# A change to a kernel

A Trainium2 kernel in raw Bass. Each change is traced through the code before it is run; then its result is given, and at the end why.

## The inputs

From the reference program:

~~~python
D_MODEL = 1024
BATCH = 1
SEQ = 1024
DEPTH = 2
DEC_BATCH = 8
DEC_SEQ = 1
PAST_LEN = 2048
PAGE_SIZE = 128
HEAD_DIM = 64
CONV_WIDTH = 256
CONV_K = 3
MLA_HEADS = 8
Q_RANK = 256
KV_RANK = 128
QK_NOPE = 64
QK_ROPE = 32
V_DIM = 64
ROPE_THETA = 10000.0
Q_BLOCK = 128
MLSTM_HEADS = 4
MLSTM_DH = 64
MLSTM_WIDTH = MLSTM_HEADS * MLSTM_DH
MLSTM_CHUNK = 64
MIX_WIDTH = CONV_WIDTH + MLA_HEADS * V_DIM + MLSTM_WIDTH
N_MIX_HEADS = MIX_WIDTH // HEAD_DIM
N_IN = 3 * CONV_WIDTH + Q_RANK + KV_RANK + QK_ROPE + 4 * MLSTM_WIDTH + 2 * MLSTM_HEADS
N_GROUPS = 4
EXPERTS_PER_GROUP = 8
N_EXPERTS = N_GROUPS * EXPERTS_PER_GROUP
TOP_K = 2
D_EXPERT = 256
MOE_BLOCK = 128
D_PLE = 256
DN_ALPHA = (2 * DEPTH) ** 0.25
DN_BETA = (8 * DEPTH) ** -0.25
LN_EPS = 1e-5
RMS_EPS = 1e-6
kernel_name = "hymba_conv_mla_mlstm_hmoe_step"
~~~

The reference program's inputs, by name, type and shape:

~~~text
x_prompt: float32 [1, 1024, 1024]
x_sample: float32 [8, 1, 1024]
cache_ckv: float32 [2, 160, 128, 128]
cache_krope: float32 [2, 160, 128, 32]
state_conv: float32 [2, 8, 2, 256]
state_mlstm_C: float32 [2, 8, 4, 64, 64]
state_mlstm_n: float32 [2, 8, 4, 64]
state_mlstm_m: float32 [2, 8, 4]
page_table: int32 [8, 16]
p_prompt: float32 [2, 1, 1024, 256]
p_sample: float32 [2, 8, 1, 256]
ln0_g: float32 [1024]
ln0_b: float32 [1024]
w_in: float32 [2, 1024, 2216]
conv_w: float32 [2, 3, 256]
q_norm_g: float32 [2, 256]
w_uq: float32 [2, 256, 768]
kv_norm_g: float32 [2, 128]
w_ukv: float32 [2, 128, 1024]
mlstm_gate_b: float32 [2, 8]
mix_norm_g: float32 [2, 1024]
w_out: float32 [2, 1024, 1024]
ln1_g: float32 [2, 1024]
ln1_b: float32 [2, 1024]
w_group: float32 [2, 1024, 4]
b_group: float32 [2, 4]
w_expert: float32 [2, 1024, 32]
b_expert: float32 [2, 32]
e_gate: float32 [2, 32, 1024, 256]
e_up: float32 [2, 32, 1024, 256]
e_down: float32 [2, 32, 256, 1024]
w_pe: float32 [2, 256, 1024]
w_pg: float32 [2, 1024, 1024]
ln2_g: float32 [2, 1024]
ln2_b: float32 [2, 1024]
~~~

## The kernel

This version passes the check below. Parts that the changes do not touch are left out, as marked.

~~~python
from contextlib import ExitStack, nullcontext
import concourse.bass as bass
from concourse import mybir
F32 = mybir.dt.float32
I32 = mybir.dt.int32
ALU = mybir.AluOpType
ACT = mybir.ActivationFunctionType
AX = mybir.AxisListType
ds = bass.ds
P = 128
D = 1024
KC = D // P
SEQ, DECB, PAST = 1024, 8, 2048
DEPTH = 2
TP = SEQ // P
NT = TP + 1
# ... lines 17 to 28 left out
NE, NG, EPG, DE = 32, 4, 8, 256
DPLE = 256
ALPHA = (2 * DEPTH) ** 0.25
LN_EPS, RMS_EPS = 1e-5, 1e-6
# ... lines 33 to 42 stand in the diff
    with eng.Fori(0, tiles // 2) as r:
        for slot in range(2):
            yield 2 * r + slot, slot, r
    if tiles % 2:
        yield tiles - 1, 0, tiles // 2
class Steps:
    def __init__(self, eng, sem, turn, steps):
        self.eng, self.sem, self.base, self.steps, self.n = eng, sem, turn * steps, steps, 0
# ... lines 51 to 55 left out
    def end(self):
        assert self.n == self.steps, (self.n, self.steps)
class Phase:
# ... lines 59 to 65 left out
    def fresh(self, name):
        self.made[name] = self.made.get(name, 0) + 1
        return name if self.made[name] == 1 else f"{name}_{self.made[name]}"
    def sb(self, name, shape, dt=F32):
        return self.ctx.enter_context(self.nc.sbuf_tensor(self.fresh(name), shape, dt))
    def ps(self, name, shape, dt=F32):
        return self.ctx.enter_context(self.nc.psum_tensor(self.fresh(name), shape, dt))
    def sem(self, name):
        s = self.ctx.enter_context(self.nc.semaphore(self.fresh(name)))
        self.sems.append(s.num)
        return s
# ... lines 77 to 104 left out
class PagedCache:
# ... lines 106 to 108 left out
        self.nc, self.ph = ph.nc, ph
# ... lines 110 to 113 left out
    def part(self, count):
# ... lines 115 to 120 left out
        (ckv, _), n = self.place(page)
        return ckv[:, n, :]
    def kr(self, page, count):
        (_, kr), n = self.place(page)
        return kr[:, n:n + count, :].rearrange("k o n -> k (o n)")
    def load(self, eng, d, layer, first, count, phase, sem=None):
        n_phys = d["cache_ckv"].shape[1]
        for p0 in range(first, first + count, 4):
            _, pages = self.nc.values_load_multi_w_load_instructions(self.table[0:1, p0:p0 + 4], engines=[eng.engine], min_val=0, max_val=n_phys - 1)
            for p, page in enumerate(pages, p0):
                eng.dma_start(self.ckv(p), d["cache_ckv"][layer, ds(page, 1)].rearrange("g k n -> (g k) n")).then_inc(sem or self.pages_loaded[phase], 16)
                eng.dma_start(self.kr(p, 1), d["cache_krope"][layer, ds(page, 1)].rearrange("g k n -> (g k) n")).then_inc(sem or self.pages_loaded[phase], 16)
# ... lines 133 to 158 left out
def stream_project_prepare(nc, d, layer, ident, cache, first):
    w_tok, row = d["sb_weight"], d["sb_row"]
    entry = layer == 0
    LAST = NT - 1
    with Phase(nc) as ph:
# ... lines 164 to 264 left out
        with nc.Block() as block:
            @block.sync
            def _(sp):
# ... lines 268 to 278 left out
                for buf, which in ((g, "g"), (b, "b")):
                    src = d[f"ln0_{which}"].partition_broadcast(P) if entry else row_of_layer(d[f"ln2_{which}"], layer - 1)
                    sp.dma_start(buf[:, :], src).then_inc(gains, 16)
# ... lines 282 to 293 left out
                for src, dst in ((of_layer(d["w_uq"], layer).rearrange("(k p) n -> p k n", k=2), wuq[:, :, :]),
# ... lines 295 to 298 left out
                    sp.dma_start(dst, src).then_inc(mp_loaded, 16)
                for src, dst in ((row_of_layer(d["mlstm_gate_b"], layer), gbias[:, :]), (d["c_headrow"], headrow[:, :, :]), (d["c_causalT"], maskT[:, :])):
                    sp.dma_start(dst, src).then_inc(ml_loaded, 16)
                sp.dma_start(cache.table[:, :], d["page_table"]).then_inc(cache.table_loaded, 16)
                sp.wait_ge(cache.table_loaded, 16)
                for t in range(NT + 1):
# ... lines 305 to 324 left out
                    if t < TP:
                        sp.wait_ge(z_ready, NZ * t + 2)
                        sp.dma_start(d["Z"][ds(PAD + t * P, P), 0:C_Q], z[:, t % 2, 0:C_Q]).then_inc(z_stored[t % 2], 16)
# ... lines 328 to 333 left out
                    if is_chunk(u):
# ... lines 335 to 337 left out
                        sp.dma_start(decays[:, :, :].rearrange("p h n -> p (h n)"),
                                     d["DECAY"].rearrange("(o h) n -> o (h n)", o=1).broadcast_to([P, NH * P])).then_inc(a_spread, 16)
# ... lines 340 to 365 left out
            def _(pool):
                if entry:
# ... lines 368 to 372 left out
                    for r in range(0, XROWS, P):
# ... lines 374 to 377 left out
                        if r >= REST:
                            pool.dma_start(d["YR"][r:r + n], zero[0:n, :]).then_inc(zero_stored, 16)
                    pool.wait_ge(zero_stored, 16 * (2 + -(-XROWS // P) + -(-(XROWS - REST) // P)))
                    return
                pool.wait_ge(d["sw"]["last_rows"], 16 * layer)
# ... lines 383 to 394 left out
            def _(pe):
# ... lines 396 to 525 left out
                def part(t, pos):
# ... lines 527 to 575 left out
            def _(dve):
                TT, TS, STT = dve.tensor_tensor, dve.tensor_scalar, dve.scalar_tensor_tensor
                ln, no, ro = Steps(dve, ln_steps, 0, 0), Steps(dve, n_steps, 0, 0), Steps(dve, r_steps, 0, 0)
                ga, rw, co = Steps(dve, g_steps, 0, 0), Steps(dve, row_steps, 0, 0), Steps(dve, c_steps, 0, 0)
                def sum_and_variance(t):
# ... lines 581 to 593 left out
                    TS(ve[:, k:k + 1], mv[:, k, 1:2], LN_EPS, None, ALU.add).then_inc(var_ready, 1)
# ... lines 595 to 608 left out
                def mean_squares(u):
                    dve.wait_ge(squares, 2 * u + 2)
                    TS(ms[:, 0:1], ss[:, 0:1], 1.0 / QR, RMS_EPS, ALU.mult, ALU.add).then_inc(ms_ready, 1)
                    TS(ms[:, 1:2], ss[:, 1:2], 1.0 / KVR, RMS_EPS, ALU.mult, ALU.add).then_inc(ms_ready, 1)
# ... lines 613 to 638 left out
                def gate_sums(u):
                    one, c1, rec = fw[:, 2], fw[:, 4], fw[:, 3]
                    dve.wait_ge(g_exp, u + 1)
                    TS(one, fw[:, 1], 1.0, None, ALU.add).then_inc(g_sum, 1)
# ... lines 643 to 649 left out
                def gate_logs(u):
# ... lines 651 to 655 left out
                    STT(fg, fg, 0.0, c1, ALU.min, ALU.subtract).then_inc(gate_ready, 1)
                def latents_out(u):
                    dve.wait_ge(lat_done, u + 1)
                    dve.tensor_copy(cT[:, :, :], f[1][:, 0:3 * P].rearrange("p (c n) -> p c n", c=3)).then_inc(cT_out, 1)
                    if u < LAST:
                        if u:
                            dve.wait_ge(k_stored, 16 * u)
                        dve.tensor_copy(kT[NOPE:QK, :, :], f[1][NOPE:QK, 3 * P:4 * P].unsqueeze(1).broadcast_to([ROPE, H, P])).then_inc(kr_out, 1)
                def gate_rows(u):
# ... lines 665 to 672 left out
                    TT(a[:, :], bs[:, :], m[:, s, :], ALU.subtract).then_inc(a_ready, 1)
# ... lines 674 to 677 left out
                    TS(w1[:, :], a[:, :], before, None, ALU.add).then_inc(w_ready, 1)
                    TS(w2[:, :], ib[:, :], a[:, P - 1:P], None, ALU.add).then_inc(w_ready, 1)
# ... lines 680 to 683 left out
                def columns_out(u):
# ... lines 685 to 689 left out
                    STT(vw[:, :, :], vx[:, :, :], DH ** -0.5, cols[:, 2 * NH:3 * NH].unsqueeze(2).broadcast_to([P, NH, VX]), ALU.mult, ALU.mult).then_inc(vw_ready, 1)
                def decay(u):
                    dve.wait_ge(a_spread, 16 * (u + 1))
                    TT(e[:, :, :], decays[:, :, :], maskT[:, :].unsqueeze(1).broadcast_to([P, NH, P]), ALU.add).then_inc(e_out, 1)
# ... lines 694 to 719 left out
                def combined(u):
                    wi, em = cols[:, 0:NH], cols[:, 3 * NH:4 * NH]
                    of_head = lambda ap: ap[:, 0:NH * VX].rearrange("p (h n) -> p h n", h=NH)
                    TT(num[:, :, :], of_head(f[5]), wi.unsqueeze(2).broadcast_to([P, NH, VX]), ALU.mult).then_inc(inter_out, 1)
# ... lines 724 to 799 left out
            def _(act):
# ... lines 801 to 920 left out
AT_UNITS = [(j, s, qb) for j in range(PAIRS) for turn in AT_ORDERS[j] for s in range(2) for qb in turn]
# ... lines 922 to 925 left out
        for n, (_, s, qb) in enumerate(AT_UNITS):
# ... lines 927 to 930 left out
def attention(nc, d, layer, ident, cache, sample, first):
    units, turned = AT_UNITS, TurnedGroups()
    finished = lambda n: 0 <= n < len(units) and units[n][1] == 1
    order = {n: i for i, n in enumerate(n for n in range(len(units)) if finished(n))}
    with Phase(nc) as ph:
# ... lines 936 to 966 left out
        with nc.Block() as block:
            @block.sync
            def _(sp):
# ... lines 970 to 987 left out
            def _(pe):
# ... lines 989 to 1010 left out
                def weighted(n):
                    j, _, qb = units[n]
# ... lines 1013 to 1017 left out
                    if order[n]:
                        pe.wait_ge(oT_ready, order[n])
                    if order[n] >= 2:
                        pe.wait_ge(y_ready, order[n] // 2 * 2)
                    for kb in range(qb + 1):
                        for g in range(4):
                            part = slice(32 * g, 32 * g + 32)
# ... lines 1025 to 1027 left out
                def output_turned(n):
                    pe.wait_ge(oT_ready, order[n] // 2 * 2 + 2)
                    pe.transpose(op[:, 2 + order[n] % 2, :], oT[:, order[n] % 2, :], ident[:, :]).then_inc(y_turned, 1)
# ... lines 1031 to 1043 left out
            def _(dve):
# ... lines 1045 to 1062 left out
                def normalised(n):
                    j, _, qb = units[n]
                    if qb == AT_ORDERS[j][0][0] and j >= 2:
                        dve.wait_ge(y_stored[j % 2], 16 * (j // 2))
                    dve.wait_ge(y_turned, order[n] // 2 * 2 + 2)
                    dve.tensor_tensor(y[:, j % 2, qb, :].rearrange("p (s n) -> p s n", s=2), op[:, 2 + order[n] % 2, :].rearrange("p (s n) -> p s n", s=2),
                                      inv[:, n // 4 % 2, small(n), :].unsqueeze(2).broadcast_to([P, 2, VD]), ALU.mult).then_inc(y_ready, 1)
# ... lines 1070 to 1083 left out
            def _(act):
                def exponentials(n):
                    _, s, qb = units[n]
# ... lines 1087 to 1096 left out
                def output_out(n):
                    act.wait_ge(o_done, order[n] + 1)
                    act.activation(oT[:, order[n] % 2, :], op[:, order[n] % 2, :], ACT.Copy).then_inc(oT_ready, 1)
                def pair_stored(j):
                    act.wait_ge(y_ready, 8 * (j + 1))
                    act.dma_start(d["Y"][0:SEQ, CONVW + 2 * j * VD:CONVW + (2 * j + 2) * VD].rearrange("(b p) n -> p b n", p=P),
                                  y[:, j % 2]).then_inc(y_stored[j % 2] if j < PAIRS - 1 else d["sw"]["last_pair"], 16)
# ... lines 1104 to 1118 left out
            def _(pool):
# ... lines 1120 to 1123 left out
                def load(t):
                    s = t % 2
                    for k in range(3):
                        pool.dma_start(cch2[:, s, k, :], d["Z"][ds(t * P + k, P), C_CC:C_CC + 2 * CONVW]).then_inc(cv_in[s], 16)
                    pool.dma_start(cb2[:, s, :], d["Z"][ds(PAD + t * P, P), C_CB:C_CB + CONVW]).then_inc(cv_in[s], 16)
# ... lines 1129 to 1141 left out
                pool.dma_start(cwr[:, :, :].rearrange("p k n -> p (k n)"),
                               d["conv_w"].rearrange("l k n -> l (k n)")[ds(layer, 1), :].broadcast_to([P, 3 * CONVW])).then_inc(cv_w, 16)
# ... lines 1144 to 1175 left out
class StepInputs:
# ... lines 1177 to 1183 left out
    def load(self, eng, d, layer):
        z = d["Z"][PAD + SEQ:PAD + SEQ + DECB]
        for c0, w, src in ((G_Q, DH, z[:, C_MQ:C_MQ + MW].rearrange("b (h n) -> b h n", h=NH)),
# ... lines 1187 to 1193 left out
            eng.dma_start(self.g[:, c0:c0 + w], src).then_inc(self.loaded, 16)
# ... lines 1195 to 1200 left out
WGU_B, WD_B = 2 * KC * DE * 4, 2 * D * 4
SLOT_B = WGU_B + WD_B
ROW_B = D * 4
R_HT = 0
R_WPG = R_HT + NT * ROW_B
# ... lines 1206 to 1212 left out
R_SQ = R_B1 + ROW_B
# ... lines 1214 to 1223 left out
class OutputInputs:
    def __init__(self, nc, ph):
        place = Place(nc, FIXED_TOP - R_END)
        self.place = place
# ... lines 1228 to 1233 left out
    def load_weights(self, eng, d, layer, buf, src, loaded):
        eng.dma_start(buf[:, :, :].rearrange("p k n -> p (k n)"), of_layer(d[src], layer).rearrange("(p k) n -> p (k n)", k=KC)).then_inc(loaded, 16)
# ... lines 1236 to 1274 left out
def sample_attention(nc, d, layer, ident, cache, step, sample, out, first):
# ... lines 1276 to 1279 left out
    place = {r: n for n, r in enumerate(SA_ROUNDS)}
    with Phase(nc) as ph:
        S = ph.sb("sa_S", [P, 2, SK])
# ... lines 1283 to 1293 left out
        on = ph.sb("sa_on", [P, 2, KVR])
# ... lines 1295 to 1311 left out
        with nc.Block() as block:
            @block.sync
            def _(sp):
                step.load(sp, d, layer)
                sp.wait_ge(d["sw"]["last_pair"], 16 * (layer + 1))
                out.load_first(sp, d, layer)
                sp.wait_ge(att_ready, 1)
                sp.dma_start(d["Y"][SEQ:SEQ + DECB, CONVW:CONVW + H * VD], att[:, :]).then_inc(d["sw"]["sample_heads"], 16)
            @block.gpsimd
            def _(pool):
                pool.memset(S[:, :, PAST + DECB:], 0.0).then_inc(S_padded, 1)
            @block.tensor
            def _(pe):
                def turned(r):
                    kind, i = SA_ROUNDS[r]
                    g, n = divmod(i, 4)
                    for j in range(4):
                        if r:
                            pe.wait_ge((out_dve, out_act)[j % 2], (3 if j % 2 == 0 else 2) * (r - 1) + j // 2 + 1)
                        for c in range(4):
                            if kind == "T":
                                src = cache.ckv((4 * g + j) * PAGES + 4 * n + c)
                            else:
                                src = S[:, i, (4 * j + c) * P:(4 * j + c + 1) * P]
# ... lines 1336 to 1363 left out
                def weighted(g):
# ... lines 1365 to 1369 left out
                    for k in range(NCH):
                        for j in range(4):
                            src = cn[:, :] if k == PAGES else cache.ckv((4 * g + j) * PAGES + k)
# ... lines 1373 to 1387 left out
                pe.wait_ge(d["sw"]["late_pages"], 32 * cache.LATE * (layer + 1))
                turned(0)
                pe.wait_ge(q_ready, 2)
                for b in range(DECB):
                    g, j = divmod(b, 4)
                    at = 256 + g * DECB
# ... lines 1394 to 1418 left out
            def _(dve):
# ... lines 1420 to 1462 left out
                dve.sem_inc(q_ready, 1)
# ... lines 1464 to 1467 left out
                dve.sem_inc(q_ready, 1)
# ... lines 1469 to 1502 left out
            def _(act):
# ... lines 1504 to 1542 left out
NR = NG + NE
class Place:
    def __init__(self, nc, base):
        self.nc, self.base = nc, base
    def at(self, name, offset, shape, dt=F32):
        return self.nc.alloc_sbuf_tensor_at(name, shape, dt, offset=self.base + offset)
# ... lines 1549 to 1559 stand in the diff
            for i in range(SLOTS):
                with eng.If(SLOTS * r + i < used):
                    yield SLOTS * r + i
def mix_route_experts(nc, d, layer, ident, step, out):
    w_tok, dx = d["sb_weight"], d["sb_row"]
    wout, mixg, y, g1, y_loaded = out.wout, out.mixg, out.y, out.g1, out.y_loaded
    place = out.place
    with Phase(nc) as ph:
# ... lines 1568 to 1580 left out
        idx = ph.sb("ro_idx", [P, NE])
        idxm = ph.sb("ro_idxm", [P, EPG])
        valid = ph.sb("ro_valid", [P, NT])
        before = ph.sb("ro_before", [P, P])
        ones = ph.sb("ro_ones", [P, P])
        part = ph.sb("ro_part", [P, 1])
# ... lines 1587 to 1595 left out
        big = ph.sb("ro_big", [P, NT, NE])
        OH = ph.sb("ro_OH", [P, 2, NT, NE])
        OS = ph.sb("ro_OS", [P, NT, NE])
        pre = ph.sb("ro_pre", [P, NT, NE])
        rank = ph.sb("ro_rank", [P, NT, NE])
        cnt = ph.sb("ro_cnt", [P, NE])
        cnti = ph.sb("ro_cnti", [P, NE], I32)
        nb = ph.sb("ro_nb", [P, NE])
        one = ph.sb("ro_one", [P, NE])
        incl = ph.sb("ro_incl", [P, NE])
# ... lines 1606 to 1611 stand in the diff
        tabf = ph.sb("ro_tabf", [P, 4])
        tabp = ph.sb("ro_tab", [P, 4], I32)
        tab = ph.sb("ex_tab", [1, 4 * P], I32)
# ... lines 1615 to 1620 left out
        assert nc.sbuf_base <= place.base, (nc.sbuf_base, place.base)
        hT = place.at("op_hT", R_HT, [P, NT, KC, P])
        wpg = place.at("op_wpg", R_WPG, [P, KC, D])
        wpe = place.at("op_wpe", R_WPE, [P, 2, D])
        pT = place.at("op_pT", R_PT, [P, 2, 2, P])
        pp = place.at("op_p", R_PP, [P, 2, DPLE])
        sig = place.at("op_sig", R_SIG, [P, 2, D])
# ... lines 1628 to 1633 stand in the diff
        slot_at = (R_WOUT, R_WOUT + SLOT_B, R_HT, R_WPG + 2048, R_WOUT - SLOT_B)
        wgu = [place.at(f"ex_wgu{s}", o, [P, 2, KC, DE]) for s, o in enumerate(slot_at)]
        wd = [place.at(f"ex_wd{s}", o + WGU_B, [P, 2, D]) for s, o in enumerate(slot_at)]
        xe = h1[:, 0:XSLOTS, :]
        xT = place.at("ex_xT", R_HT + SLOT_B, [P, 2, KC, P])
        sil = place.at("ex_sil", R_HT + SLOT_B + 2 * ROW_B, [P, 2, DE])
        he = place.at("ex_h", R_HT + SLOT_B + 2 * ROW_B + 2048, [P, 2, DE])
        heT = place.at("ex_hT", R_WPG, [P, 2, 2, P])
        ye = place.at("ex_y", R_WPG + 2048 + SLOT_B, [P, 2, D])
        assert slot_at[1] + SLOT_B <= R_END
        assert R_HT + SLOT_B + 2 * ROW_B + 4096 <= R_WPG and R_WPG + 2048 + SLOT_B + 2 * ROW_B <= slot_at[4]
# ... lines 1645 to 1652 left out
        tpe, gu, htp, yp = (four(0), four(1)), (pair(2), pair(3)), (bank[4], bank[5]), (bank[6], bank[7])
# ... lines 1654 to 1658 left out
        x_ready, var_ready, xd_done, h1_ready = (ph.sem(n) for n in ("x_ready", "var_ready", "xd_done", "h1_ready"))
        th_done, th_dve, th_act, l_done, fold_steps, lT_ready, lb_done, l_ready = (
            ph.sem(n) for n in ("th_done", "th_dve", "th_act", "l_done", "fold_steps", "lT_ready", "lb_done", "l_ready"))
        pt_done, pT_ready, g_done, e_done = (ph.sem(n) for n in ("pt_done", "pT_ready", "g_done", "e_done"))
        sig_done, mul_done, base_ready = (ph.sem(n) for n in ("sig_done", "mul_done", "base_ready"))
# ... lines 1664 to 1669 stand in the diff
        y_all_done, tp_done, xT_dve, gu_done = (ph.sem(n) for n in ("y_all_done", "tp_done", "xT_dve", "gu_done"))
        sil_done, h_ready, ht_done, hT_ready, y_done = (ph.sem(n) for n in ("sil_done", "h_ready", "ht_done", "hT_ready", "y_done"))
        y_dve, rest_ended, last_rows = ph.sem("y_dve"), ph.sem("rest_ended"), d["sw"]["last_rows"]
        rest_free, rest_in, rest_tp, rest_xT, rest_gu, rest_sil, rest_h = (
            ph.sem(n) for n in ("rest_free", "rest_in", "rest_tp", "rest_xT", "rest_gu", "rest_sil", "rest_h"))
        rest_ht, rest_hT, rest_y, rest_out, rest_stored = (ph.sem(n) for n in ("rest_ht", "rest_hT", "rest_y", "rest_out", "rest_stored"))
        scattered = d["sw"]["scattered"]
# ... lines 1677 to 1683 stand in the diff
                def load_x(t):
                    sp.dma_start(h1[:, t, :], d["y_all"][rows(t)]).then_inc(x_loaded[t % 2], 16)
                load_x(0)
                sp.wait_ge(d["sw"]["sample_heads"], 16 * (layer + 1))
                sp.dma_start(b1[:, :], row_of_layer(d["ln1_b"], layer)).then_inc(c_loaded, 16)
                for buf, src in ((rb[:, :], row_of_layer(d["b_route"], layer)),
                                 (wr[:, :, :].rearrange("p k n -> p (k n)"), of_layer(d["w_route"], layer).rearrange("(p k) n -> p (k n)", k=KC))):
                    sp.dma_start(buf, src).then_inc(r_loaded, 16)
                load_x(1)
                for t in range(NT - 2):
# ... lines 1694 to 1706 left out
                    if t == 2:
                        for buf, src in ((wpe[:, :, :].rearrange("p k n -> p (k n)"), of_layer(d["w_pe"], layer).rearrange("(p k) n -> p (k n)", k=2)),
                                         (idx[:, :], d["c_idx"]), (valid[:, :], d["c_valid"]), (before[:, :], d["c_before"]), (part[:, :], d["c_part"])):
                            sp.dma_start(buf, src).then_inc(r_loaded, 16)
# ... lines 1711 to 1725 stand in the diff
                sp.wait_ge(r_ready, 2)
                sp.dma_start(tab[:, :].rearrange("o (b n) -> o b n", n=4), tabp[:, :]).then_inc(tab_loaded, 16)
                sp.wait_ge(scattered, SCATTERS * (layer + 1))
                for q in range(XSLOTS):
# ... lines 1730 to 1732 left out
                load_gate_up(2)
                load_down(2)
                sp.wait_ge(e_done, NT)
                load_gate_up(3)
# ... lines 1737 to 1739 left out
                load_gate_up(4)
                load_down(4)
                todo = [(last_quad(e - SLOTS) + 0.5, 0, load_gate_up, e) for e in range(SLOTS, NE)]
                todo += [(last_quad(e - SLOTS) + 1.5, 1, load_down, e) for e in range(SLOTS, NE)]
                todo += [(q - XSLOTS - 0.5, 2, load_rows, q) for q in range(XSLOTS, QUADS)]
                for _, kind, load, n in sorted(todo, key=lambda a: a[0:2]):
# ... lines 1746 to 1749 left out
                    else:
                        sp.wait_ge(tp_done, 2 * (n - XSLOTS) + 2)
                    load(n)
                sp.wait_ge(tab_loaded, 16)
                used = sp.value_load(tab[0:1, TOTAL:TOTAL + 1], min_val=0, max_val=BLOCKS)
                for b in rest_turns(sp, used):
                    e = sp.value_load(tab[0:1, ds(4 * b, 1)], min_val=0, max_val=NE - 1)
                    row = sp.value_load(tab[0:1, ds(4 * b + 1, 1)], min_val=0, max_val=XROWS - P)
                    sp.wait_ge(rest_free, b + 1)
                    sp.dma_start(xe[:, 0, :], d["XR"][ds(row, P)]).then_inc(rest_in, 16)
                    for n, w in enumerate(("e_gate", "e_up")):
                        sp.dma_start(wgu[0][:, n].rearrange("p k n -> p (k n)"),
                                     d[w][ds(layer, 1), ds(e, 1)].rearrange("l e (p k) n -> (l e p) (k n)", k=KC)).then_inc(rest_in, 16)
                    sp.dma_start(wd[0][:, :].rearrange("p k n -> p (k n)"),
                                 d["e_down"][ds(layer, 1), ds(e, 1)].rearrange("l e (p k) n -> (l e p) (k n)", k=2)).then_inc(rest_in, 16)
            @block.gpsimd
            def _(pool):
# ... lines 1767 to 1773 left out
            def _(pe):
# ... lines 1775 to 1805 left out
                def h_turned(t):
                    pe.wait_ge(h1_ready, t + 1)
# ... lines 1808 to 1840 left out
                def rows_turned(q):
                    pe.wait_ge(x_in[q % XSLOTS], 16 * (q // XSLOTS + 1))
# ... lines 1843 to 1913 left out
                for t in range(NT):
# ... lines 1915 to 1926 left out
                    if t == 0:
# ... lines 1928 to 1930 left out
                        pe.matmul(bank[7][:, 0:NT * NE], before[:, :], OS[:, :, :].rearrange("p t e -> p (t e)"), start=True, stop=True).then_inc(r_pe, 1)
                def units(q):
                    for j, e in enumerate(experts_of(q)):
                        yield slice(j * UNIT, (j + 1) * UNIT), e % SLOTS
                def gate_up(q):
# ... lines 1936 to 1938 left out
                    for e in range(NE):
                        if first_quad(e) == q:
                            pe.wait_ge(gu_in[e % SLOTS], 32 * (e // SLOTS + 1))
# ... lines 1942 to 1953 left out
                def down(q):
# ... lines 1955 to 1957 left out
                    for e in range(NE):
                        if first_quad(e) == q:
                            pe.wait_ge(wd_in[e % SLOTS], 16 * (e // SLOTS + 1))
# ... lines 1961 to 1976 left out
                pe.sem_inc(rest_free, 1)
                pe.wait_ge(tab_loaded, 16)
                used = pe.value_load(tab[0:1, TOTAL:TOTAL + 1], min_val=0, max_val=BLOCKS)
                for b in rest_turns(pe, used):
# ... lines 1981 to 1998 left out
                    pe.sem_inc(rest_free, 1)
            @block.scalar
            def _(act):
# ... lines 2002 to 2082 left out
                def stored_rows(q):
                    act.wait_ge(y_dve, 2 * q + 2)
                    act.dma_start(d["YR"][rows(q)], ye[:, q % 2, :]).then_inc(stored[q % 2] if q < QUADS - 1 else last_rows, 16)
                for q in range(QUADS):
# ... lines 2087 to 2090 left out
                stored_rows(QUADS - 1)
                act.sem_inc(rest_stored, 16)
                act.wait_ge(tab_loaded, 16)
                used = act.value_load(tab[0:1, TOTAL:TOTAL + 1], min_val=0, max_val=BLOCKS)
                for b in rest_turns(act, used):
                    row = act.value_load(tab[0:1, ds(4 * b + 1, 1)], min_val=0, max_val=XROWS - P)
# ... lines 2097 to 2106 stand in the diff
            def _(dve):
                TT, TS = dve.tensor_tensor, dve.tensor_scalar
                st = Steps(dve, steps, 0, 0)
                def sample_step():
# ... lines 2111 to 2113 left out
                    def do(ins):
                        z.did(ins)
                        z.wait()
# ... lines 2117 to 2121 left out
                    do(TS(col(16), col(1), -1.0, None, ALU.mult))
# ... lines 2123 to 2125 left out
                    do(TS(col(4), col(3), 1.0, None, ALU.add))
                    do(TS(col(5), col(4), -1.0, None, ALU.add))
                    do(TT(col(5), col(3), col(5), ALU.subtract))
# ... lines 2129 to 2133 left out
                    do(dve.scalar_tensor_tensor(col(7), col(1), 0.0, col(5), ALU.min, ALU.subtract))
                    do(TT(col(9), col(7), m0, ALU.add))
                    do(TT(col(10), col(9), col(0), ALU.max))
                    do(TT(col(11), col(0), col(10), ALU.subtract))
                    do(TT(col(12), col(9), col(10), ALU.subtract))
                    do(TS(k, k, DH ** -0.5, None, ALU.mult))
                    z.did(TT(msbig[:, 0, :], q, k, ALU.mult))
                    do(TT(msbig[:, 1, :], q, n, ALU.mult))
                    do(dve.tensor_reduce(c[:, 17:19], msbig[:, :, :], AX.X, ALU.add))
                    z.did(TT(CQ[:, :, :], C[:, :, :], q.unsqueeze(1).broadcast_to([P, VR, DH]), ALU.mult))
# ... lines 2144 to 2147 left out
                    do(dve.tensor_reduce(num[:, :], CQ[:, :, :], AX.X, ALU.add))
                    do(dve.scalar_tensor_tensor(col(19), col(18), w, col(21), ALU.mult, ALU.add))
                    do(TS(num[:, :], num[:, :], w, None, ALU.mult))
# ... lines 2151 to 2161 left out
                    dve.sem_inc(s_ready, 1)
                    z.end()
                    yield
                def head_norm(t):
# ... lines 2166 to 2170 left out
                    TS(ss[:, :], ss[:, :], 1.0 / 64, RMS_EPS, ALU.mult, ALU.add).then_inc(ms_ready, 1)
# ... lines 2172 to 2196 left out
                def layer_normed(t):
# ... lines 2198 to 2200 left out
                    dve.sem_inc(var_ready, 1)
# ... lines 2202 to 2208 left out
                    TT(h1[:, t, :], h1[:, t, :], b1[:, :], ALU.add).then_inc(h1_ready, 1)
# ... lines 2210 to 2254 left out
                def do(ins):
                    q.did(ins)
                    q.wait()
# ... lines 2258 to 2286 left out
                for k in range(2):
                    for g in range(NG):
                        q.did(TT(OH[:, k, :, g * EPG:(g + 1) * EPG], oh[:, k], ohg[:, :, g:g + 1].broadcast_to([P, NT, EPG]), ALU.mult))
                q.wait()
                for k in range(2):
                    q.did(TT(OH[:, k], OH[:, k], bt(valid[:, :], NE), ALU.mult))
# ... lines 2293 to 2296 left out
                dve.sem_inc(r_ready, 1)
                dve.wait_ge(r_act, 2)
                do(TS(m1[:, :], f1[:, :], 1.0, None, ALU.add))
# ... lines 2300 to 2302 left out
                def gate(t):
                    dve.wait_ge(e_done, t + 1)
                    if t == TP:
                        dve.wait_ge(sig_done, 2 * t + 2)
                        for part, cols in sample_parts():
                            st.did(TT(sq[0:SROWS, cols], op[1][part, 0:SCOLS], sig[part, t % 2, 0:SCOLS], ALU.mult))
                        st.wait()
                        dve.sem_inc(mul_done, 1)
                        st.did(TS(sig[:, t % 2, :], h1[:, t, :], ALPHA, None, ALU.mult))
# ... lines 2312 to 2319 left out
                    dve.sem_inc(mul_done, 1)
# ... lines 2321 to 2329 left out
                for t in range(1, NT):
                    q.wait()
                    q.did(TT(pre[:, t, :], tot[:, (t - 1) * NE:t * NE], pre[:, t - 1, :], ALU.add))
# ... lines 2333 to 2339 stand in the diff
                do(dve.tensor_tensor_scan(incl[:, :], one[:, :], cnt[:, :], 0.0, ALU.mult, ALU.add))
                do(dve.tensor_tensor_scan(bincl[:, :], one[:, :], nb[:, :], 0.0, ALU.mult, ALU.add))
# ... lines 2342 to 2350 stand in the diff
                for k in range(2):
                    do(TT(big[:, :, :], rank[:, :, :], OH[:, k], ALU.mult))
                    do(dve.tensor_reduce(dxf[:, k, :], big[:, :, :], AX.X, ALU.add))
                do(dve.tensor_copy(dx[:, :, :], dxf[:, :, :]))
                dve.sem_inc(dx_ready, 1)
                do(TS(tx[:, :], bincl[:, :], part[:, 0:1], None, ALU.is_le))
                do(dve.tensor_reduce(tabf[:, 0:1], tx[:, :], AX.X, ALU.add))
                do(TS(tx[:, :], idx[:, :], tabf[:, 0:1], None, ALU.is_equal))
                do(TT(ty[:, :], start[:, :], bstart[:, :], ALU.subtract))
                do(TT(ty[:, :], ty[:, :], tx[:, :], ALU.mult))
                do(dve.tensor_reduce(tabf[:, 1:2], ty[:, :], AX.X, ALU.add))
                do(dve.scalar_tensor_tensor(tabf[:, 1:2], part[:, :], float(P), tabf[:, 1:2], ALU.mult, ALU.add))
                do(TS(tabf[:, 1:2], tabf[:, 1:2], float(REST), float(XROWS - P), ALU.add, ALU.min))
                do(dve.tensor_copy(tabf[:, 2:3], bincl[:, NE - 1:NE]))
                do(dve.memset(tabf[:, 3:4], 0.0))
                do(dve.tensor_copy(tabp[:, :], tabf[:, :]))
                dve.sem_inc(r_ready, 1)
# ... lines 2368 to 2371 left out
                def rows_out(q):
                    if q >= 2:
                        dve.wait_ge(stored[q % 2], 16 * (q // 2))
                    dve.wait_ge(y_done, q + 1)
                    dve.tensor_copy(ye[:, q % 2, 0:512], yp[0][:, :]).then_inc(y_dve, 1)
                    dve.wait_ge(y_all_done, q + 1)
                    dve.tensor_copy(ye[:, q % 2, 512:], yp[1][:, :]).then_inc(y_dve, 1)
                for q in range(QUADS):
                    dve.wait_ge(sil_done, q + 1)
                    TT(he[:, q % 2, :], sil[:, q % 2, :], gu[q % 2][:, 1, :], ALU.mult).then_inc(h_ready, 1)
                    if q + 1 < QUADS:
                        rows_turned(q + 1)
                    if q:
                        rows_out(q - 1)
                    dve.wait_ge(ht_done, q + 1)
# ... lines 2387 to 2393 stand in the diff
                    dve.wait_ge(rest_tp, b + 1)
                    for n in range(2):
                        last = dve.tensor_copy(xT[:, 0, 4 * n:4 * n + 4, :], tpe[n])
                    last.then_inc(rest_xT, 1)
                    dve.wait_ge(rest_sil, b + 1)
                    TT(he[:, 0, :], sil[:, 0, :], gu[0][:, 1, :], ALU.mult).then_inc(rest_h, 1)
                    dve.wait_ge(rest_ht, b + 1)
                    dve.tensor_copy(heT[:, 0, :, :], htp[0]).then_inc(rest_hT, 1)
# ... lines 2402 to 2408 stand in the diff
    with Phase(nc) as ph:
        g = ph.sb("fi_g", [P, D])
        b = ph.sb("fi_b", [P, D])
# ... lines 2412 to 2414 left out
        r2 = ph.sb("fi_r2", [P, NT, D])
# ... lines 2416 to 2425 left out
        stored = [ph.sem(f"stored{i}") for i in range(4)]
# ... lines 2427 to 2429 left out
        with nc.Block() as block:
            @block.sync
            def _(sp):
# ... lines 2433 to 2437 left out
                for t in range(NT):
                    sp.wait_ge(o_ready, t + 1)
                    sp.dma_start(d["y_all"][rows(t)], o[:, t % 4, :]).then_inc(stored[t % 4], 16)
                for s in range(4):
                    sp.wait_ge(stored[s], 16 * len(range(s, NT, 4)))
            @block.gpsimd
            def _(pool):
                pool.wait_ge(d["sw"]["last_rows"], 16 * LAYERS)
                for t in range(NT):
# ... lines 2447 to 2449 left out
                    for k, r in ((0, r1), (1, r2)):
                        pool.indirect_dma_start(r[0:m, t, :], None, d["YR"], bass.IndirectOffsetOnAxis(ap=row[0:m, k, t:t + 1], axis=0),
                                                bounds_check=XROWS - P - 1, oob_is_err=True).then_inc(gathered[t], 16)
            @block.tensor
            def _(pe):
                pe.wait_ge(diag_ready, 2 * NT)
                for t in range(NT):
# ... lines 2457 to 2462 left out
                    for n in range(2):
                        for k, r in ((0, r1), (1, r2)):
                            last = pe.matmul(acc[t % 4][:, n * 512:(n + 1) * 512], diag[:, k, t, :], r[:, t, n * 512:(n + 1) * 512],
                                             start=False, stop=(k == 1))
# ... lines 2467 to 2472 stand in the diff
                    k = t % 2
                    for n in range(2):
                        dve.wait_ge(summed, 2 * t + n + 1)
# ... lines 2476 to 2501 left out
            def _(act):
# ... lines 2503 to 2505 left out
                for t in range(NT):
# ... lines 2507 to 2510 left out
                    if t >= 4:
                        act.wait_ge(stored[t % 4], 16 * (t // 4))
                    act.activation(o[:, t % 4, :], acc[t % 4][:, :], ACT.Identity, bias=shift[:, k:k + 1], scale=rs[:, k:k + 1]).then_inc(scaled, 1)
def decoder_trunk(nc, d):
# ... lines 2515 to 2519 left out
    with ExitStack() as ctx:
        ident = ctx.enter_context(nc.sbuf_tensor("ident", [P, P], F32))
        d["sb_weight"] = ctx.enter_context(nc.sbuf_tensor("route_weight", [P, 2, NT], F32))
        d["sb_row"] = ctx.enter_context(nc.sbuf_tensor("route_row", [P, 2, NT], mybir.dt.uint32))
        d["sw"] = {n: ctx.enter_context(nc.semaphore(f"sw_{n}")) for n in
                   ("zero_stored", "cv_w", "cv_in0", "cv_in1", "cv_out0", "cv_out1", "cv_state", "late_pages", "scattered", "rows_in", "last_rows", "last_pair", "sample_heads")}
        with Phase(nc) as ph:
            got = ph.sem("ident_loaded")
            with nc.Block() as block:
                @block.sync
                def _(sp):
                    sp.dma_start(ident[:, :], d["c_ident"]).then_inc(got, 16)
                    sp.wait_ge(got, 16)
        for layer in range(LAYERS):
# ... lines 2534 to 2546 left out
LAYERS = DEPTH
# ... lines 2548 to 2604 left out
~~~

## The check

Each version is built for the chip and then run in the instruction-level simulator with its race detector on. The run must end, and the outputs must be finite and agree with the reference within bounds. A version can fail by a data race, a semaphore race, a deadlock, NaN or inf, wrong values, a read of memory that it has not written, or a refusal by the build. The simulator fills memory that was never written with NaN and refuses most reads of bytes that still belong to an earlier tile.

## Change 1, to the kernel above

~~~diff
--- before.py
+++ after.py
@@ -33,10 +33,12 @@
 SCALE = float(QK) ** -0.5
 PAGES, PAGE = PAST // P, P
 NEG = -1e30
-UNIT, UNITS = 32, 3
-CAP = UNIT * UNITS
-QUADS = NE * CAP // P
-REST = NE * CAP
+UNIT, CAP = 32, 64
+TRIPLES = 19
+TWOS = NE - TRIPLES
+TURNS = [4] + [n for _ in range(TWOS) for n in (2, 3)] + [3] * (TRIPLES - TWOS - 1)
+QUADS = sum(TURNS) * UNIT // P
+REST = sum(TURNS) * UNIT
 BLOCKS = 2 * (SEQ + DECB) // (CAP + 1) + 1
 XROWS = REST + 2 * (SEQ + DECB) + P
 def tile_turns(eng, tiles=NT):
@@ -1549,11 +1551,12 @@
 SLOTS = 5
 XSLOTS = 4
 def first_quad(e):
-    return UNITS * e * UNIT // P
+    return sum(TURNS[:e]) * UNIT // P
 def last_quad(e):
-    return (UNITS * (e + 1) - 1) * UNIT // P
+    return (sum(TURNS[:e + 1]) - 1) * UNIT // P
 def experts_of(q):
-    return [(4 * q + j) // UNITS for j in range(4)]
+    units = [e for e in range(NE) for _ in range(TURNS[e])]
+    return units[4 * q:4 * q + 4]
 def rest_turns(eng, used):
     with eng.Fori(0, -(-BLOCKS // SLOTS)) as r:
         with eng.If(SLOTS * r < used):
@@ -1606,6 +1609,13 @@
         start = ph.sb("ro_start", [P, NE])
         bincl = ph.sb("ro_bincl", [P, NE])
         bstart = ph.sb("ro_bstart", [P, NE])
+        key = ph.sb("ro_key", [P, NE])
+        cap = ph.sb("ro_cap", [P, NE])
+        late = ph.sb("ro_late", [P, NE])
+        order = ph.sb("ro_order", [P, NE])
+        turnf = ph.sb("ro_turnf", [P, 1])
+        turnp = ph.sb("ro_turnp", [P, 1], I32)
+        turn = ph.sb("ex_turn", [1, NE], I32)
         tx = ph.sb("ro_tx", [P, NE])
         ty = ph.sb("ro_ty", [P, NE])
         dxf = ph.sb("ro_dxf", [P, 2, NT])
@@ -1628,6 +1638,7 @@
         wr = place.at("op_wr", R_WR, [P, KC, NR])
         b1 = place.at("op_b1", R_B1, [P, D])
         sq = place.at("op_sq", R_SQ, [P, D])
+        among = place.at("ro_among", R_SQ, [P, NE, NE])
         G = place.at("ms_G", R_PT, [P, G_ALL])
         CQ = place.at("ms_CQ", R_SIG, [P, VR, DH])
         VK = place.at("ms_VK", R_SIG + ROW_B, [P, VR, DH])
@@ -1664,6 +1675,7 @@
         r_steps, r_act, r_pe, r_ready = (ph.sem(n) for n in ("r_steps", "r_act", "r_pe", "r_ready"))
         s_steps, s_acts, s_rep, s_ready, s_out = (ph.sem(n) for n in ("s_steps", "s_acts", "s_rep", "s_ready", "s_out"))
         tab_loaded, dx_ready = ph.sem("tab_loaded"), ph.sem("dx_ready")
+        turn_ready, turn_loaded = ph.sem("turn_ready"), ph.sem("turn_loaded")
         x_in = [ph.sem(f"x_in{i}") for i in range(XSLOTS)]
         gu_in, wd_in = ([ph.sem(f"{n}{i}") for i in range(SLOTS)] for n in ("gu_in", "wd_in"))
         stored = ph.sem2("stored")
@@ -1677,7 +1689,8 @@
         SCATTERS = 16 * 2 * NT
         TOTAL = 2
         CONSTS = 16 * 7
-        assert QUADS * P == REST and QUADS >= XSLOTS and QUADS % 2 == 0
+        assert len(TURNS) == NE and QUADS * P == REST and QUADS >= XSLOTS
+        RS = QUADS % 2
         with nc.Block() as block:
             @block.sync
             def _(sp):
@@ -1711,15 +1724,20 @@
                         out.load_weights(sp, d, layer, wpg, "w_pg", wpg_loaded)
                 def load_rows(q):
                     sp.dma_start(xe[:, q % XSLOTS, :], d["XR"][rows(q)]).then_inc(x_in[q % XSLOTS], 16)
-                def load_gate_up(e, src=None, done=None):
+                def load_gate_up(e):
                     s = e % SLOTS
+                    expert = sp.value_load(turn[0:1, e:e + 1], min_val=0, max_val=NE - 1)
                     for n, w in enumerate(("e_gate", "e_up")):
                         sp.dma_start(wgu[s][:, n].rearrange("p k n -> p (k n)"),
-                                     d[w][layer, e].rearrange("(p k) n -> p (k n)", k=KC)).then_inc(gu_in[s], 16)
+                                     d[w][ds(layer, 1), ds(expert, 1)].rearrange("l e (p k) n -> (l e p) (k n)", k=KC)).then_inc(gu_in[s], 16)
                 def load_down(e):
                     s = e % SLOTS
-                    sp.dma_start(wd[s][:, :].rearrange("p k n -> p (k n)"), d["e_down"][layer, e].rearrange("(p k) n -> p (k n)", k=2)).then_inc(wd_in[s], 16)
-                sp.wait_ge(h1_ready, NT)
+                    expert = sp.value_load(turn[0:1, e:e + 1], min_val=0, max_val=NE - 1)
+                    sp.dma_start(wd[s][:, :].rearrange("p k n -> p (k n)"),
+                                 d["e_down"][ds(layer, 1), ds(expert, 1)].rearrange("l e (p k) n -> (l e p) (k n)", k=2)).then_inc(wd_in[s], 16)
+                sp.wait_ge(turn_ready, 1)
+                sp.dma_start(turn[:, :].rearrange("o (b n) -> o b n", n=1), turnp[0:NE, :]).then_inc(turn_loaded, 16)
+                sp.wait_ge(turn_loaded, 16)
                 for e in range(2):
                     load_gate_up(e)
                     load_down(e)
@@ -2097,10 +2115,10 @@
                     act.wait_ge(rest_gu, b + 1)
                     act.activation(sil[:, 0, :], gu[0][:, 0, :], ACT.Silu).then_inc(rest_sil, 1)
                     act.wait_ge(rest_out, b + 1)
-                    act.dma_start(d["YR"][ds(row, P)], ye[:, 0, :]).then_inc(rest_stored, 16)
+                    act.dma_start(d["YR"][ds(row, P)], ye[:, RS, :]).then_inc(rest_stored, 16)
                 for s in range(2):
                     act.wait_ge(base_stored[s], 16 * (NT // 2 + 1 - s))
-                    act.wait_ge(stored[s], 16 * (QUADS // 2 - s))
+                    act.wait_ge(stored[s], 16 * len(range(s, QUADS - 1, 2)))
                 act.wait_ge(rest_stored, 16 * used + 16)
                 act.sem_inc(rest_ended, 1)
             @block.vector
@@ -2333,7 +2351,30 @@
                 q.wait()
                 do(TT(cnt[:, :], tot[:, (NT - 1) * NE:NT * NE], pre[:, NT - 1, :], ALU.add))
                 do(TT(rank[:, :, :].rearrange("p t e -> p (t e)"), bef[:, 0:NT * NE], pre[:, :, :].rearrange("p t e -> p (t e)"), ALU.add))
-                do(TS(cnt[:, :], cnt[:, :], float(CAP), 0.0, ALU.subtract, ALU.max))
+                do(dve.scalar_tensor_tensor(key[:, :], cnt[:, :], float(2 * NE), idx[:, :], ALU.mult, ALU.subtract))
+                do(TT(among[:, :, :], key[:, :].unsqueeze(1).broadcast_to([P, NE, NE]), key[:, :].unsqueeze(2).broadcast_to([P, NE, NE]), ALU.is_gt))
+                do(dve.tensor_reduce(order[:, :], among[:, :, :], AX.X, ALU.add))
+                do(TS(tx[:, :], order[:, :], float(TRIPLES), None, ALU.is_lt))
+                do(TS(ty[:, :], order[:, :], 1.0, None, ALU.is_lt))
+                do(TT(key[:, :], tx[:, :], ty[:, :], ALU.add))
+                do(TS(cap[:, :], key[:, :], float(UNIT), float(CAP), ALU.mult, ALU.add))
+                do(TS(late[:, :], order[:, :], float(TWOS), None, ALU.max))
+                do(TS(key[:, :], late[:, :], -1.0, float(TRIPLES + NE - 1), ALU.mult, ALU.add))
+                do(TT(key[:, :], key[:, :], tx[:, :], ALU.mult))
+                do(dve.scalar_tensor_tensor(key[:, :], order[:, :], 2.0, key[:, :], ALU.mult, ALU.add))
+                do(TS(key[:, :], key[:, :], float(1 - 2 * TRIPLES), None, ALU.add))
+                do(TS(key[:, :], key[:, :], part[:, 0:1], None, ALU.is_equal))
+                do(TT(key[:, :], key[:, :], idx[:, :], ALU.mult))
+                do(dve.tensor_reduce(turnf[:, :], key[:, :], AX.X, ALU.add))
+                do(dve.tensor_copy(turnp[:, :], turnf[:, :]))
+                dve.sem_inc(turn_ready, 1)
+                do(TS(late[:, :], late[:, :], -2.0, float(5 * TRIPLES - 3 + 2 * TWOS), ALU.mult, ALU.add))
+                do(TT(late[:, :], late[:, :], tx[:, :], ALU.mult))
+                do(dve.scalar_tensor_tensor(tx[:, :], order[:, :], 5.0, late[:, :], ALU.mult, ALU.add))
+                do(TT(tx[:, :], tx[:, :], ty[:, :], ALU.subtract))
+                do(TS(tx[:, :], tx[:, :], float(4 - 5 * TRIPLES), float(UNIT), ALU.add, ALU.mult))
+                do(TT(cnt[:, :], cnt[:, :], cap[:, :], ALU.subtract))
+                do(TS(cnt[:, :], cnt[:, :], 0.0, None, ALU.max))
                 do(TS(cnti[:, :], cnt[:, :], float(P - 1), None, ALU.add))
                 do(TS(cnti[:, :], cnti[:, :], 7, None, ALU.arith_shift_right))
                 do(dve.tensor_copy(nb[:, :], cnti[:, :]))
@@ -2342,9 +2383,9 @@
                 do(TT(start[:, :], incl[:, :], cnt[:, :], ALU.subtract))
                 do(TT(bstart[:, :], bincl[:, :], nb[:, :], ALU.subtract))
                 do(TS(bstart[:, :], bstart[:, :], float(P), None, ALU.mult))
-                do(TS(tx[:, :], idx[:, :], float(CAP), None, ALU.mult))
-                do(dve.scalar_tensor_tensor(ty[:, :], start[:, :], float(REST - CAP), tx[:, :], ALU.add, ALU.subtract))
-                do(TS(big[:, :, :], rank[:, :, :], float(CAP), None, ALU.is_ge))
+                do(dve.scalar_tensor_tensor(ty[:, :], start[:, :], float(REST), tx[:, :], ALU.add, ALU.subtract))
+                do(TT(ty[:, :], ty[:, :], cap[:, :], ALU.subtract))
+                do(TT(big[:, :, :], rank[:, :, :], cap[:, :].unsqueeze(1).broadcast_to([P, NT, NE]), ALU.is_ge))
                 do(TT(big[:, :, :], big[:, :, :], ty[:, :].unsqueeze(1).broadcast_to([P, NT, NE]), ALU.mult))
                 do(TT(rank[:, :, :], rank[:, :, :], tx[:, :].unsqueeze(1).broadcast_to([P, NT, NE]), ALU.add))
                 do(TT(rank[:, :, :], rank[:, :, :], big[:, :, :], ALU.add))
@@ -2387,7 +2428,7 @@
                     dve.tensor_copy(heT[:, q % 2, :, :], htp[q % 2]).then_inc(hT_ready, 1)
                 rows_out(QUADS - 1)
                 for s in range(2):
-                    dve.wait_ge(stored[s], 16 * (QUADS // 2 - s))
+                    dve.wait_ge(stored[s], 16 * len(range(s, QUADS - 1, 2)))
                 dve.wait_ge(tab_loaded, 16)
                 used = dve.value_load(tab[0:1, TOTAL:TOTAL + 1], min_val=0, max_val=BLOCKS)
                 for b in rest_turns(dve, used):
@@ -2402,7 +2443,7 @@
                     dve.wait_ge(rest_y, b + 1)
                     dve.wait_ge(rest_stored, 16 * b + 16)
                     for n in range(2):
-                        last = dve.tensor_copy(ye[:, 0, n * 512:(n + 1) * 512], yp[n][:, :])
+                        last = dve.tensor_copy(ye[:, RS, n * 512:(n + 1) * 512], yp[n][:, :])
                     last.then_inc(rest_out, 1)
 def combine_last(nc, d, layer, ident):
     w_tok, row = d["sb_weight"], d["sb_row"]
@@ -2467,6 +2508,7 @@
                         last.then_inc(summed, 1)
             @block.vector
             def _(dve):
+                dve.wait_ge(d["sw"]["last_rows"], 16 * LAYERS)
                 dve.memset(r1[:, TP, :], 0.0).then_inc(zeroed, 1)
                 dve.memset(r2[:, TP, :], 0.0).then_inc(zeroed, 1)
                 def sum_and_variance(t):
~~~

### Trace

1. Hunks in order.
 - Constants: `UNITS` goes; `TURNS`, `CAP = 64`, `QUADS`, `REST`, and through them `BLOCKS` and `XROWS`.
 - `first_quad`, `last_quad`, `experts_of` read `TURNS`.
 - New SBUF tensors: `key`, `cap`, `late`, `order`, `turnf`, `turnp`, `turn`; `among` is placed over `sq`.
 - New semaphores `turn_ready`, `turn_loaded`; the even-`QUADS` assert becomes `RS`.
 - SP: weight loads take a register expert; `wait_ge(h1_ready, NT)` becomes a wait on `turn_ready` and a DMA of `turn`.
 - ACT and DVE: `stored` totals, and `ye[:, RS]` for the rest.
 - DVE routing: ranks, caps, start rows, over-capacity rows.
 - `combine_last`: DVE waits for `last_rows`.

2. Constants. `TWOS` = 13. `TURNS` has 1 + 26 + 5 = 32 entries, sum 4 + 65 + 15 = 84. `REST` = 84*32 = 2688, `QUADS` = 21, 21*128 = 2688, so the assert holds and `RS` = 1. `BLOCKS` = 2064//65 + 1 = 32; an over-capacity expert needs at least 65 pairs, so 31 is the true maximum. `rest_turns` makes 7 trips of 5, each under `If`. `XROWS` = 4880. The zero fill makes 39 `XR` stores (last n = 16) and 18 for r >= 2688; the pool's wait counts 39 and ceil(2192/128) = 18.

3. Is the rank sound? `key = cnt*64 - idx` is distinct per expert and at most 132096, exact in fp32. `among[p,e,f] = key[f] > key[e]`; reducing over f gives the number of larger experts, 0 to 31 without ties. Partitions agree if `cnt` does, and the later code already uses it that way.

4. Caps: order 0 gives tx+ty = 2, cap 128; 1 to 18 give 96; 19 to 31 give 64. These are 4, 3 and 2 units.

5. Turn position. For order >= 19 it is 2*order - 37: 19 gives 1, 31 gives 25, the odd places holding 2 in `TURNS`. For order < 19 it is 2*order + 50 - max(order,13) - 37: 0 gives 0, 12 gives 24, 13 gives 26, 14 gives 27, 18 gives 31. All 32 places are filled once and sizes match. Partition p sums `idx` where the place equals `part`, so `turnp[p]` is the expert of turn p; partitions past 31 give 0.

6. Start rows, in units. Constant 5*19-3+26 = 118. Order 0: 118-26-1-91 = 0. Order 1: 5+92-91 = 6 = 4+2. Order 13: 65+92-91 = 66 = 4+60+2. Order 14: 70+118-28-91 = 69. Order 18: 81, and 81+3 = 84. Order 19: 95-91 = 4; order 20: 9. All agree with prefix sums of `TURNS`. The indicator in `tx` is read before `tx` is overwritten, and `tx` is not touched again before the row formula.

7. Overflow: `ty = start + REST - tx - cap`, so an overflowing pair gets rank - cap + start + REST. `cap` broadcasts over tiles. Rest table rows start at `REST` and `cnt` is the excess over `cap`; consistent.

8. Does `among` harm `sq`? It is 32*32*4 = 4096 bytes, exactly `sq`. The printed uses of `sq` are DVE scratch in `gate`, on the same engine; `among` is written and read under `do`, which waits. Uses in left-out lines are not seen. A weight DMA into those bytes waits for `turn_ready`, which DVE raises after the reduce is complete.

9. Does removing `h1_ready` free a buffer too early? Ranks need counts from the logits of every tile, and `h_turned(t)` waits `h1_ready` t+1; so `turn_ready` comes after all of the old condition. Nothing printed that DVE needs before `turn_ready` is loaded by SP after it: `idx` and `part` load at t == 2. No cycle appears.

10. Who writes `turn`? DVE writes `turnp`, `do` waits, `sem_inc(turn_ready, 1)`; SP waits, DMAs [32,1] into [1,32,1], and waits 16 before any `value_load`. That shape is the form `tab` uses with n = 4. The full 16 means all data landed, as the Trainium skill's DMA page states. The weight views are those of the rest loop. Some 64 loads on SP each feed the next DMAs; the page-table loads already make that many register values.

11. Can five slots deadlock with turns of two units? Between e-5 and e stand at least 2+3+2+3 = 10 units, so first_quad(e) >= last_quad(e-5) + 2. A gate load for quad q sits at q-1.5 or earlier; earlier queue entries wait for down(q-3) at most, rows for quad q-2 or so. A down load sits at q-0.5 or earlier and follows waits up to gate_up(q-1) and rows_turned(q-1), which precede down(q). The order holds. Slot waits in left-out lines cannot be read. A quad such as units 8 to 11 holds turns 2,3,3,4: three slots, fine.

12. `stored` counts: q = 0..19 go to `stored`, ten each; `len(range(0,20,2))` = `len(range(1,20,2))` = 10. `rows_out(20)` waits `stored[0]` at 160, reachable. q = 20 goes to `last_rows` from `ye[:,0]`.

13. The last quad now uses index 0 of `xT`, `sil`, `gu`, `he`, `heT`, `htp`, which the rest also uses. Is any still read? PE's down(20) waits for `heT`, which follows `h_ready`, `sil_done` and gate_up(20); so `gu[0]`, `htp[0]`, `xe[:,0]` and `xT[0]` are finished. ACT reaches the rest after `y_dve` 42, after the `sil` read. DVE writes `heT[0]` after `y_all_done` 21, so down(20) is complete. `wd[0]` holds turn 30, whose unit 80 is in quad 20. The rest load of `wd[0]` follows `rest_free`; PE's end of `down` is left out. `ye[:,1]` last stored q = 19, waited for.

14. `ye[:,0]` may still be in flight when the phase ends, at other addresses than the old `ye[:,1]`. In `combine_last` the DVE memsets now wait for `last_rows`; the gathers already do. The next layer's pool waits `last_rows`; which other buffer of `stream_project_prepare` lies over those bytes is in left-out lines.

15. Space: four [P,32] rows, `turn` and two columns add about 650 bytes under `nc.sbuf_base <= place.base`; the total cannot be formed.

16. Weighing: the arithmetic, counts and semaphore chains all close. Remaining doubts are the bytes under the in-flight `ye[:,0]` in the next layer, left-out uses of `sq`, and space. The riskiest new access is SP's `value_load` of `turn`, closed by `sp.wait_ge(turn_loaded, 16)`. The forecast is a pass.

Verdict before the run: it passes the check (chance of passing: 78 in 100).

### Result

The version passed the check.

## Why change 1 passed

A near version failed with a data race:

~~~text
RaceCondition: Single-core race (core 0)
WRITE(fi_r2) without proper synchronization with prior op READ(ex_y_24431) that updates sw_last_rows to 32, but this WRITE only waited on sw_last_rows >= 16. The prior op is SDMA packets on HWDGE queue of Activation (qActDynamicHW) engines 0,1,2,3,4,5,6,7,8,9,10,11,12,13,14,15 (#85 on engine 0).
Prior Instruction I-28683 : ACT DMACopy wait:S[y_dve_2]>=42 out=[dt.float32@scratch_YR_set+2621440:[[1024, 128], [1, 1024]]] in=[dt.float32@ex_y_24431_set:[[2048, 128], [1, 1024]]] queue=qActDynamicHW mode=Copy oob_is_err=True cce_op=AluOpType.bypass single_packet=False ant_dge_precooked=True  update:S[sw_last_rows]+=16
[cut]
~~~

From that version to this one:

~~~diff
--- before.py
+++ after.py
@@ -2509,4 +2509,5 @@
             @block.vector
             def _(dve):
+                dve.wait_ge(d["sw"]["last_rows"], 16 * LAYERS)
                 dve.memset(r1[:, TP, :], 0.0).then_inc(zeroed, 1)
                 dve.memset(r2[:, TP, :], 0.0).then_inc(zeroed, 1)
~~~

The easiest break is the last quad's store. `QUADS` falls from 24 to 21, so the last quad moves from index 23 to 20, and `ye[:, q % 2, :]` becomes half 0 instead of half 1. That store signals only `last_rows`; the `stored` waits do not cover it, so it can be in flight when `combine_last` reuses SBUF.

The passing version keeps this right with `dve.wait_ge(d["sw"]["last_rows"], 16 * LAYERS)`, that is 32, before the two memsets. The near version lacks only that line. Its message pairs `WRITE(fi_r2)` with I-28683. That store waits for `y_dve_2` at 42 = 2*20+2, reads `ex_y` with row step 2048 and no offset printed (half 0), and writes `YR` at 2621440 = 2560*1024, row 2560 = 20*128. The write had waited only for 16, while this store raises the count to 32.

The rule comes from the message: a write needs proper synchronization with the in-flight read, here a wait on the count that the read raises. In the old kernel the last store read half 1, which likely lay clear of these memsets, while half 0 was covered by `stored` and `rest_stored`. Addresses are not printed.

On a chip. No chip run of this version is shown, and a pass in the simulator leaves that open.

The trace in hindsight. The forecast was right. Step 14 decided it: it saw `ye[:,0]` in flight at new addresses and quoted the DVE wait on `last_rows` as the cover. Step 16 ranked the `turn` load riskier; the near version's run shows that the memsets were the place that broke.

False: step 2, "31 is the true maximum". At most 13 first blocks cost 65 pairs and every other block at least 97, so 31 would need 13*65 + 18*97 = 2591, above 2064. `BLOCKS` = 32 is still ample.

Steps 8, 11 and 13 leaned on left-out lines, and step 10's register comparison was a guess. The pass settles, for the simulator, the space in step 15, the left-out `sq` uses and the next layer's buffers in step 14.

To carry over. When a change alters the parity of a double-buffered loop's count, find which half the last unwaited store now reads, and check that the next phase's first writer over those bytes is ordered behind that store's completion, as by a wait for its full semaphore count.
